# A change to a kernel

A Trainium2 kernel in raw Bass. Each change is traced through the code before it is run; then its result is given, and at the end why.

## The inputs

From the reference program:

~~~python
D_MODEL = 1024
BATCH = 1
SEQ = 512
DEPTH = 2
CHUNK = 64
Q_BLOCK = 128
N_A_LAYERS = DEPTH // 2
N_B_LAYERS = DEPTH - N_A_LAYERS
CONV_WIDTH = 31
D_FF = 4 * D_MODEL
N_HEADS = 8
QK_NOPE_DIM = 128
QK_ROPE_DIM = 64
QK_HEAD_DIM = QK_NOPE_DIM + QK_ROPE_DIM
V_HEAD_DIM = 128
Q_LORA_RANK = 384
KV_LORA_RANK = 256
ROPE_BASE = 10000.0
RMS_EPS = 1e-6
LN_EPS = 1e-5
DEPTH_2 = 1
DN_HEADS = 4
DN_HEAD_DIM = 128
DN_WIDTH = DN_HEADS * DN_HEAD_DIM
DN_QKV_WIDTH = 3 * DN_WIDTH
DN_CONV = 4
DN_CHUNK = 64
SWA_HEADS = 8
SWA_KV_HEADS = 2
SWA_HEAD_DIM = 64
SWA_GROUP = SWA_HEADS // SWA_KV_HEADS
SWA_WIDTH = SWA_HEADS * SWA_HEAD_DIM
SWA_KV_WIDTH = SWA_KV_HEADS * SWA_HEAD_DIM
WINDOW = 128
SWA_BLOCK = 128
REL_BUCKETS = 32
REL_MAX_DIST = 128
N_BRANCHES = 2
D_FF_2 = ((8 * D_MODEL // 3 + 255) // 256) * 256
D_IN = DN_QKV_WIDTH + DN_WIDTH + 2 * DN_HEADS + SWA_WIDTH + 2 * SWA_KV_WIDTH + N_BRANCHES * D_MODEL
EPS = 1e-6
_drawn_inputs = setup_inputs
def setup_inputs(seed=0):
    out = dict(first_inputs(seed))
    for name, value in second_inputs(seed + 1).items():
        if name != "x":
            out[name + "_2"] = value
    return out
def setup_inputs(seed=0):
    import zlib
    import numpy as np
    out = dict(_drawn_inputs(seed))
    spreads = {}
    factors = {'conv_b_pw1': 2.763,
     'conv_ln_b': 2.687,
     'mla_q_norm_g': 3.72,
     'attn_norm_2': 8.0,
     'dn_out_norm_2': 8.0,
     'swa_q_norm_2': 8.0,
     'swa_k_norm_2': 8.0,
     'swa_sinks_2': 200.0,
     'rel_bias_2': 23.291,
     'ffn_norm_2': 7.877}
    for name, (base, spread) in spreads.items():
        noise = np.random.default_rng([zlib.crc32(name.encode()), seed]).standard_normal(out[name].shape)
        drawn = base * np.exp(spread * noise) if base else spread * noise
        out[name] = __import__('jax').numpy.asarray(drawn.astype(out[name].dtype))
    for name, factor in factors.items():
        out[name] = (out[name] * factor).astype(out[name].dtype)
    return out
~~~

## The kernel

This version passes the check below. Parts that the changes do not touch are left out, as marked.

~~~python
import math
from contextlib import ExitStack
import concourse.bass as bass
from concourse import mybir
from concourse.alu_op_type import AluOpType as ALU
F32 = mybir.dt.float32
F32R = mybir.dt.float32r
ACT = mybir.ActivationFunctionType
AX_X = mybir.AxisListType.X
P = 128
SEQ = 512
TT = SEQ // P
D = 1024
DT = D // P
D_FF = 4096
FF_BLOCKS = D_FF // D
# ... lines 17 to 100 left out
def build(nc, A, out):
    ctx = ExitStack()
    with ctx:
# ... lines 104 to 115 left out
        Y = sb("Y", [P, DT, SEQ])
# ... lines 117 to 120 left out
        RS = sb("RS", [P, SEQ])
# ... lines 122 to 124 left out
        ps = ctx.enter_context(nc.psum_tensor("ps", [P, 8, SEQ], F32))
        SUMS, ROOT, SHIFT, REST_MEAN = 4, 5, 0, 3
# ... lines 127 to 155 left out
        dn_square = (E[:, 5, :], RS[:, :])
# ... lines 157 to 224 left out
        shift_summed, shift_ready, tile_shifted, products_shifted, rest_summed, rest_squared, var_ready, centred = map(
            sem, ("shift_summed", "shift_ready", "tile_shifted", "products_shifted", "rest_summed", "rest_squared", "var_ready",
                  "centred"))
        mean_ready, rest_centred = sem("mean_ready"), sem("rest_centred")
# ... lines 229 to 284 left out
        def rs_pair(tok=slice(0, SEQ)):
            return RS[:, tok].unsqueeze(1).to_broadcast([P, 2, tok.stop - tok.start])
# ... lines 287 to 301 left out
        def _(sp):
# ... lines 303 to 324 left out
            for c, n in runs(2, N_CHUNK, (START["pw2"] + 2, START["ffn_1"] + 4)
                              + tuple(range(START["ffn_0"] + 4, START["ffn_0"] + 5 + SW_H)) + tuple(range(START["side"] + 4, START["side"] + 13))):
                if START["side"] + 4 <= c < START["side"] + 12:
                    j = c - START["side"] - 4
                    emptied(sp, START["side"] + j)
                    sp.dma_start(branch_scratch.ap()[j], RS[:, :]).then_inc(branch_stored, 16)
# ... lines 331 to 365 left out
        def _(pool):
            def rest(c, h=0):
# ... lines 368 to 371 left out
                pool.tensor_tensor(wlo[:, p, 0:w], wraw[:, p, 0:w], whi[:, p, 0:w],
                                   ALU.subtract).then_inc(lo_ready, 1)
            def add_products(j, h=0):
                for i in range(1, POOL_TAPS):
# ... lines 376 to 378 left out
                    pool.tensor_tensor(pool_sum[j % 2], product[0] if i == 1 else pool_sum[j % 2], product[i],
                                       ALU.add).then_inc(products_added, 1)
# ... lines 381 to 389 left out
            def shift(j):
                pool.wait_ge(conv_ready, j + 1)
                pool.tensor_tensor(Y[:, j, :], Y[:, j, :], RS[:, :], ALU.subtract).then_inc(tile_shifted, 1)
# ... lines 393 to 399 left out
            pool.tensor_tensor(pool_sum[1], pool_sum[1], RS[:, :], ALU.subtract).then_inc(products_shifted, 1)
# ... lines 401 to 403 left out
            pool.wait_ge(mean_ready, 1)
            for j in range(DT // 2, DT):
                pool.tensor_tensor(Y[:, j, :], Y[:, j, :], RS[:, :], ALU.subtract).then_inc(rest_centred, 1)
            def out_rest():
# ... lines 408 to 411 left out
                pool.tensor_tensor(wlo[:, p, 0:CW // 2], wraw[:, p, 0:CW // 2], whi[:, p, 0:CW // 2],
                                   ALU.subtract).then_inc(out_lo, 1)
                pool.wait_ge(hi_ready, c + 1)
                pool.tensor_tensor(wlo[:, p, CW // 2:CW], wraw[:, p, CW // 2:CW], whi[:, p, CW // 2:CW],
                                   ALU.subtract).then_inc(lo_ready, 1)
# ... lines 417 to 433 left out
        def _(act):
# ... lines 435 to 439 left out
            def head(c, h=0):
# ... lines 441 to 447 left out
                act.activation(whi[:, p, 0:w], wraw[:, p, 0:w], ACT.Copy).then_inc(hi_ready, 1)
# ... lines 449 to 465 left out
            def split_heads(name, dst, n=8, j0=0):
                for j in range(j0, j0 + n):
                    act.wait_ge(root_read, READS0[name] + j + 1)
                    act.activation(dst(j), NT[:, (SPLIT0[name] + j) % 2, :], ACT.Copy).then_inc(split_hi, 1)
            def root_table():
                act.preload_act_table_set("natural_log_exp_and_others")
            def boundary(i):
# ... lines 473 to 481 left out
                def post_root_of(half):
                    act.wait_ge(post_summed, 2 * i + half + 1)
                    step(act.activation(POST[half], POST[half], ACT.Ln, scale=1.0 / D, bias=eps_rms))
                    act.activation(POST[half], POST[half], ACT.Exp, scale=-0.5).then_inc(post_root, 1)
                def high(s, j, half):
                    (name, at, hi, _), hi_sem, _, _ = pre_norms(i)[s]
                    act.wait_ge(resid_half, DT * i + DT // 2 * half + j // 2 + 1)
                    act.activation(hi[:, j, TOK[half]], resid[:, j, TOK[half]], ACT.Copy,
# ... lines 490 to 495 left out
                for m in range(2):
# ... lines 497 to 503 left out
                    if m == 0 and i == MIX0:
                        act.wait_ge(rel_summed, 1)
                        act.activation(rel_rows, ps[0:SW_H, 6, 0:RELW], ACT.Copy).then_inc(rel_copied, 1)
# ... lines 507 to 530 left out
            def pre_root_of(i):
                act.wait_ge(pre_summed, i + 1)
                sums = ps[:, PRE_SUMS[i], :]
                step(act.activation(sums, sums, ACT.Ln, scale=1.0 / D, bias=eps_rms))
                act.activation(RS[:, :], sums, ACT.Exp, scale=-0.5).then_inc(pre_root, 1)
# ... lines 536 to 543 left out
            def first_weights(c, half):
# ... lines 545 to 547 left out
                return act.activation(whi[:, c, w], wraw[:, c, w], ACT.Copy)
            first_weights(0, 0).then_inc(first_hi, 1)
            root("mix0_pre", D, eps_rms)
# ... lines 551 to 554 left out
            first_weights(1, 1).then_inc(hi_ready, 1)
            split_heads("mix0_pre", lambda j: xh[:, j, :], 2, 6)
            act.wait_ge(vecs_loaded, 16)
            act.wait_ge(ones_loaded, 16)
            act.preload_act_table_set("sigmoid_and_others")
            c0 = START["pw1"]
            def tap_weights(j, h=0):
                if not isinstance(h, int) or j + 2 * h >= 2:
                    act.wait_ge(pe_taps_done, h * 2 + (j - 1))
                for k in range(PE_TAPS):
                    ins = act.activation(diag[j % 2][k], ident, ACT.Copy, scale=tap(k, j, h))
                ins.then_inc(diag_ready, 1)
            def sigmoid(j, h=0):
                multiplied(act, c0 + j, h)
                bias_ = (vec("b_pw1", DT + 2 * h + j) if isinstance(h, int) else
                         PV[:, bass.ds(h * 2 + (VEC["b_pw1"] + DT + j), 1)])
                act.activation(SQ[:, j % 2, :], ps[:, 2 * (j % 2) + 1, :], ACT.Sigmoid,
                               bias=bias_).then_inc(gate_ready, 1)
            def conv_products(j, h=0):
                gated(act, j, h)
                for i in range(POOL_TAPS):
                    if i >= 4:
                        act.wait_ge(products_added, h * (2 * POOL_TAPS - 2) +
                                    (j * (POOL_TAPS - 1) + max(1, i - 4)))
                    elif i == 0 and not (isinstance(h, int) and j == 0):
                        act.wait_ge(products_added, h * (2 * POOL_TAPS - 2) + j * (POOL_TAPS - 1))
                    src = shifted(PE_TAPS + i, j, h)
                    act.activation(product[i].unsqueeze(1), src.unsqueeze(1) if isinstance(h, int) else src, ACT.Copy,
                                   scale=tap(PE_TAPS + i, j, h)).then_inc(products_scaled, 1)
            tap_weights(0)
            tap_weights(1)
            for i in range(LAST_TAPS):
                act.activation(last_diag[i], ident, ACT.Copy, scale=tap(PE_TAPS + POOL_TAPS + i, 1, DT // 2 - 1))
            sigmoid(0)
            head(c0 + 2)
            conv_products(0)
            sigmoid(1)
            head(c0 + 3)
            conv_products(1)
            with act.Fori(1, DT // 2 - 1) as h:
                for j in range(2):
                    tap_weights(j, h)
                    sigmoid(j, h)
                    head(c0 + j + 2, h)
                    conv_products(j, h)
            for j in range(2):
                tap_weights(j, DT // 2 - 1)
                if j:
                    act.wait_ge(shift_summed, 1)
                    step(act.activation(ps[:, SHIFT, :], ps[:, SHIFT, :], ACT.Copy, scale=1.0 / P))
                    act.activation(RS[:, :], ps[:, SHIFT, :], ACT.Copy).then_inc(shift_ready, 1)
                sigmoid(j, DT // 2 - 1)
                head(c0 + j + DT)
                conv_products(j, DT // 2 - 1)
            root_table()
            for j in range(DT):
                if j < DT - 1:
                    act.wait_ge(tile_shifted, j + 1)
                else:
# ... lines 614 to 621 stand in the diff
            base = SPLIT0["ln"]
            for j in range(DT):
                act.wait_ge(root_read, READS0["ln"] + j + 1)
                if j >= 2:
                    act.wait_ge(split_done, base + j - 1)
                step(act.activation(NT[:, (base + j) % 2, :], Y[:, j, :], ACT.Silu,
                                    scale=vec("ln_g", j), bias=vec("ln_b", j)))
                act.activation(hh[:, j, :], NT[:, (base + j) % 2, :], ACT.Copy).then_inc(split_hi, 1)
            root_table()
            c0 = START["pw2"]
            boundary(MIX0)
            def ffn(layer):
                c0 = START[f"ffn_{layer}"]
                def block_of(b, n=8):
                    for j in range(n):
                        c = c0 + j
                        p = c % 2
                        first = isinstance(b, int) and b == 0
                        if j < 4:
                            emptied(act, c, b * 4)
                            if first and j == 1:
                                head(c + 2)
                            if not isinstance(b, int) or 4 * b + j >= 2:
                                act.wait_ge(hidden_ready, b * 4 + (16 * layer + j - 1))
                            t = Z[:, 2 * p:2 * p + 2, :]
                            act.activation(hh[:, 2 * j:2 * j + 2, :], t, ACT.Square)
                            act.activation(Z[:, 4 + 2 * p:6 + 2 * p, :], t, ACT.Square).then_inc(hidden_sq, 1)
                        if not (first and j < 2):
                            head(c + 2, b * 4)
                head(c0 + 2)
                pre_root_of(2 * layer)
                block_of(0)
                with act.Fori(1, FF_BLOCKS - 1) as b:
                    block_of(b)
                block_of(FF_BLOCKS - 1, 4)
                boundary(2 * layer + 1)
            ffn(0)
            def copy_pair(c, dst):
                multiplied(act, c)
                act.activation(dst, ps[:, pair(c):pair(c) + 2, :], ACT.Copy).then_inc(pair_free[c % 2], 1)
            pre_root_of(FFN0)
            c0 = START["latent"]
            emptied(act, c0)
            for j in range(2):
                square("kv", E[:, j, :], j)
            head(c0 + 3)
            root("kv", KV_LORA, eps_rms)
            split_heads("kv", lambda j: xh[:, j, :], 2)
            emptied(act, c0 + 1)
            square("q", E[:, 3, :], 0)
            head(c0 + 4)
            emptied(act, c0 + 2)
            square("q", E[:, 4, :], 1)
            c = START["uk"]
            copy_pair(c, Z[:, 0:2, :])
            head(c + 2)
            square("q", E[:, 5, :], 2)
            copy_pair(c + 1, Z[:, 2:4, :])
            head(c + 3)
# ... lines 681 to 692 left out
            for m in range(4):
                c = START["uv"] + m
                multiplied(act, c)
                act.activation(V[:, :, m * 256:(m + 1) * 256],
                               ps[:, pair(c):pair(c) + 2, :].rearrange("p b (t n) -> p (b t) n", n=256),
                               ACT.Copy).then_inc(pair_free[c % 2], 1)
# ... lines 699 to 702 left out
            def attend(n_keys, scale, group, dst):
                def back(it):
# ... lines 705 to 708 left out
                    act.activation(SQ[:, it % 2, 0:nk], ps[:, TURN[it % 2], 0:nk], ACT.Copy).then_inc(probs_back, 1)
                def output(g):
                    act.wait_ge(pv_done, group * (g + 1))
                    act.activation(dst(g), ps[:, OUTPUT[g % 2], :], ACT.Copy).then_inc(split_hi, 1)
# ... lines 713 to 749 left out
            act.activation(sv_tok.rearrange("p (b t n) -> p b t n", t=2, n=P), sv_ba[:, :, :, 0:P],
                           ACT.Copy).then_inc(pair_free[c % 2], 1)
# ... lines 752 to 759 left out
            def decays():
                act.wait_ge(decay_summed, 1)
                act.activation(cols("cum"), ps[:, STAT, 0:16], ACT.Copy)
# ... lines 763 to 774 left out
            def unit_back(u):
# ... lines 776 to 778 left out
                act.activation(unit_halves(SQ[:, u % 2, :], u), unit_halves(ps[:, UNIT_TURN, :], u),
                               ACT.Copy).then_inc(probs_back, 1)
            def unit_output(j):
                act.wait_ge(pv_done, UNIT0 + 4 * (j + 1))
                act.activation(hh[:, 4 + j, :], ps[:, UNIT_OUT, :], ACT.Copy).then_inc(split_hi, 1)
            def z_copy(s):
# ... lines 785 to 789 left out
                act.activation(Z[:, s, :], ps[:, slot_bank(s), :], ACT.Copy).then_inc(
# ... lines 791 to 834 left out
            def copy_out(n):
                r = other_rows(n)
                act.wait_ge(o_ready, n + 1)
                act.activation(out_tile(n // 2)[r], by_head(ps[r, WS, :]), ACT.Copy).then_inc(o_copied, 1)
            def norm_out(t):
# ... lines 840 to 847 left out
                for h in range(DN_H):
                    ins = act.activation(out_tile(t)[:, h, :], out_tile(t)[:, h, :], ACT.Copy,
                                         scale=col("ba", DN_H * t + h))
                ins.then_inc(out_scaled, 1)
            def side_sigmoid(j):
                act.wait_ge(side_clamped, j + 1)
                step(act.activation(RS[:, :], RS[:, :], ACT.Exp, scale=-1.0))
                step(act.activation(RS[:, :], RS[:, :], ACT.Ln, bias=1.0))
                act.activation(RS[:, :], RS[:, :], ACT.Exp, scale=-1.0).then_inc(side_gated, 1)
            for t in range(TT):
# ... lines 858 to 867 left out
                for h in range(DN_H):
                    k, hp = DN_H * t + h, slice(h * P, (h + 1) * P)
                    act.activation(kbe[:, hp], ps[:, K_TOK, hp], ACT.Copy, scale=col("beta_exp", k))
                    act.activation(k_rev(t)[:, h, :], ps[:, K_TOK, hp], ACT.Copy, scale=col("rev_exp", k))
                    ins = act.activation(vb_u(t)[:, h, :], ps[:, V_TOK, hp], ACT.Copy, scale=col("beta", k))
# ... lines 873 to 876 left out
                act.activation(a_turn, ps[:, A_TURN, :], ACT.Copy).then_inc(at_ready, 1)
# ... lines 878 to 885 left out
                act.activation(state_w[par], by_head(ps[:, W_BANK, :]), ACT.Copy).then_inc(w_copied, 1)
                act.wait_ge(u_ready, t + 1)
                act.activation(vb_u(t), by_head(ps[:, U_BANK, :]), ACT.Copy).then_inc(u_copied, 1)
# ... lines 889 to 899 left out
            def out_weights():
# ... lines 901 to 903 left out
                act.activation(whi[:, p, 0:CW // 2], wraw[:, p, 0:CW // 2], ACT.Copy).then_inc(out_hi, 1)
                act.activation(whi[:, p, CW // 2:CW], wraw[:, p, CW // 2:CW], ACT.Copy).then_inc(hi_ready, 1)
            merge_gates(0)
            for i in range(DN_H):
                act.wait_ge(gated_ready, i + 1)
                act.activation(hh[:, 4 + i, :], ps[:, OUT_TURN + i, :], ACT.Copy).then_inc(split_hi, 1)
# ... lines 910 to 912 left out
            for m in range(4):
# ... lines 914 to 920 left out
                act.activation(xh[:, 2 * m:2 * m + 2, :], ps[:, pair(c):pair(c) + 2, :], ACT.Copy).then_inc(merged_hi, 1)
# ... lines 922 to 924 left out
            def out_boundary():
# ... lines 926 to 932 left out
                def high(j, half):
                    added(j // 2, half)
                    act.activation(hi[:, j, TOK[half]], resid[:, j, TOK[half]], ACT.Copy,
# ... lines 936 to 959 left out
            for c0, n, k0 in gated_blocks():
                for j in range(n):
# ... lines 962 to 968 left out
                    act.activation(in_form(c, hh[:, j, :]), value, ACT.Copy).then_inc(hidden_hi, 1)
# ... lines 970 to 973 left out
        def _(dve):
# ... lines 975 to 981 left out
            def norm_split(name, src, gain, hi, lo, n=8, between=None, ahead_of_last_low=None):
# ... lines 983 to 986 left out
                def rest(j):
                    dve.wait_ge(split_hi, base + j + 1)
                    dve.tensor_tensor(lo(j), NT[:, (base + j) % 2, :], hi(j), ALU.subtract).then_inc(split_done, 1)
# ... lines 990 to 1001 left out
            def weights_low(c):
# ... lines 1003 to 1006 left out
                dve.tensor_tensor(wlo[:, p, 0:w], wraw[:, p, 0:w], whi[:, p, 0:w], ALU.subtract).then_inc(lo_ready, 1)
            def boundary(i, full, evacuate):
# ... lines 1009 to 1019 left out
                def add(m, half):
                    dve.wait_ge(scaled, 2 * DT * i + DT * half + 2 * m + 2)
                    r = resid[:, 2 * m:2 * m + 2, TOK[half]]
                    dve.tensor_tensor(r, r, Y[:, 2 * m:2 * m + 2, TOK[half]], ALU.add).then_inc(resid_half, 1)
                def low(s, j, half):
                    (name, at, hi, lo), hi_sem, lo_sem, base = pre_norms(i)[s]
                    dve.wait_ge(hi_sem, base + DT * half + j + 1)
                    dve.scalar_tensor_tensor(out=lo[:, j, TOK[half]], in0=resid[:, j, TOK[half]], scalar=vec(name, at + j),
                                             in1=hi[:, j, TOK[half]], op0=ALU.mult,
                                             op1=ALU.subtract).then_inc(lo_sem, 1)
                for m in range(2):
# ... lines 1031 to 1035 left out
                    ins = dve.tensor_tensor(NT[:, m, :], SQ[:, 0, :], SQ[:, 1, :], ALU.add)
                    if m:
                        step(ins)
                        ins = dve.tensor_tensor(presum, NT[:, 0, :], NT[:, 1, :], ALU.add)
# ... lines 1040 to 1043 left out
                for n in range(2):
                    ins = dve.tensor_tensor(presum[:, TOK[0]], presum[:, TOK[0]], sq_half[:, n, :], ALU.add)
# ... lines 1046 to 1055 left out
                add(0, 0)
                add(1, 0)
# ... lines 1058 to 1062 left out
                add(2, 0)
# ... lines 1064 to 1068 left out
                add(3, 0)
# ... lines 1070 to 1076 left out
                for m in range(2):
                    scale(2 * m, 1)
                    scale(2 * m + 1, 1)
                    add(m, 1)
                for m in range(2):
# ... lines 1082 to 1085 left out
                    add(m + 2, 1)
# ... lines 1087 to 1091 left out
                for half in range(2):
                    dve.wait_ge(pre_sq, DT * i + DT // 2 * (half + 1))
                    for n in (4, 2, 1):
                        ins = dve.tensor_tensor(Z[:, 0:n, TOK[half]], Z[:, 0:n, TOK[half]], Z[:, n:2 * n, TOK[half]],
                                                ALU.add)
# ... lines 1097 to 1106 left out
            for m in range(1, DT // 2):
                dve.wait_ge(squares_ready, 2 * m + 2)
                step(dve.tensor_tensor(Y[:, 0:2, :], Y[:, 0:2, :], Y[:, 2 * m:2 * m + 2, :], ALU.add))
            dve.tensor_tensor(Y[:, 0, :], Y[:, 0, :], Y[:, 1, :], ALU.add).then_inc(squares_added, 1)
            dve.wait_ge(vecs_loaded, 16)
            def first_weights_low(c, w, ready, done):
                ready()
                dve.tensor_tensor(wlo[:, c, w], wraw[:, c, w], whi[:, c, w], ALU.subtract).then_inc(done, 1)
# ... lines 1115 to 1122 left out
            def gate(j, h=0):
# ... lines 1124 to 1129 left out
                dve.scalar_tensor_tensor(out=dst, in0=ps[:, 2 * at:2 * at + 1, :], scalar=bias_,
                                         in1=SQ[:, at:at + 1, :], op0=ALU.add, op1=ALU.mult).then_inc(pair_free[at], 1)
            def tap_add(j, h, chain, m, done, taps=DVE_TAPS, shifted_sum=False):
# ... lines 1133 to 1136 left out
                x = shifted(k, j, h)
                if isinstance(h, int):
                    x = x.unsqueeze(1)
                was = acc
                if m:
                    dve.wait_ge(taps_done, done)
                elif chain == 0:
                    dve.wait_ge(pe_taps_done, h * 2 + (j + 1))
                elif shifted_sum:
                    dve.wait_ge(products_shifted, 1)
                    was = pool_sum[at].unsqueeze(1)
                else:
                    dve.wait_ge(products_added, h * (2 * POOL_TAPS - 2) + (j + 1) * (POOL_TAPS - 1))
                    was = pool_sum[at].unsqueeze(1)
                last = chain and m == taps - even - 1
                dve.scalar_tensor_tensor(out=NT[:, at:at + 1, :] if last else acc, in0=x, scalar=tap(k, j, h), in1=was,
                                         op0=ALU.mult, op1=ALU.add).then_inc(taps_done, 1)
            def tile_sum(j, h, done):
                at = j % 2
                dve.wait_ge(taps_done, done)
                t = 2 * h + j if isinstance(h, int) else h * 2 + j
                summed = Y[:, t:t + 1, :] if isinstance(h, int) else Y[:, bass.ds(t, 1), :]
                b_dw = vec("b_dw", t) if isinstance(h, int) else PV[:, bass.ds(h * 2 + (VEC["b_dw"] + j), 1)]
                dve.scalar_tensor_tensor(out=summed, in0=ps[:, TAP_BANK[at]:TAP_BANK[at] + 1, :],
                                         in1=NT[:, at:at + 1, :], op0=ALU.add, op1=ALU.add,
                                         scalar=b_dw).then_inc(conv_ready, 1)
            def end_and_begin(j, h, n):
                for m in range(HALF_CHAIN):
                    tap_add(j - 1, h, 1, HALF_CHAIN + m, n + (2 * m - 1))
                    tap_add(j, h, 0, m, n + 2 * m)
                tile_sum(j - 1, h, n + (2 * HALF_CHAIN - 1))
            def middle(j, h, n, first, last):
                for m in range(first, last):
                    tap_add(j, h, 1, m, n + (2 * m - 1))
                    tap_add(j, h, 0, HALF_CHAIN + m, n + 2 * m)
            gate(0)
            evens = 2 * HALF_CHAIN - 1
            for m in range(evens):
                tap_add(0, 0, 0, m, m)
            gate(1)
            for m in range(HALF_CHAIN):
                tap_add(0, 0, 1, m, evens + m)
            tap_add(0, 0, 0, evens, evens)
            begun = 3 * HALF_CHAIN
            with dve.Fori(0, DT // 2 - 1) as h:
                for j in range(1, 3):
                    n = h * (2 * DVE_TAPS) + (begun + (j - 1) * DVE_TAPS)
                    end_and_begin(j, h, n)
                    middle(j, h, n + 2 * HALF_CHAIN, 0, 1)
                    gate(j + 1, h)
                    middle(j, h, n + 2 * HALF_CHAIN, 1, HALF_CHAIN)
            j, h, left = 1, DT // 2 - 1, DVE_TAPS - LAST_TAPS
            n = begun + (DT - 2) * DVE_TAPS
            for m in range(HALF_CHAIN):
                tap_add(0, h, 1, HALF_CHAIN + m, n + m - (m == 0))
            n += HALF_CHAIN
            tile_sum(0, h, n)
            tap_add(1, h, 0, 0, n, left)
            for m in range(left // 2):
                tap_add(1, h, 0, m + 1, n + max(2 * m, 1), left)
# ... lines 1197 to 1211 stand in the diff
                    if j < DT // 2:
                        dve.wait_ge(centred, j + 1)
# ... lines 1214 to 1221 stand in the diff
                                      ALU.subtract).then_inc(split_done, 1)
            def out_of(m, half, c):
                return Y[:, 2 * m:2 * m + 2, TOK[half]], half_bank(c, half)
            def mix_boundary(i):
                def full(m):
                    c = LAST[i] - 3 + m
                    if i == MIX0:
                        for n in range(2):
                            ins = dve.tensor_scalar(Y[:, 2 * m + n, :], ps[:, pair(c) + n, :], vec("b_pw2", 2 * m + n),
                                                    None, ALU.add)
                        return ins
                    return dve.tensor_copy(Y[:, 2 * m:2 * m + 2, :], ps[:, pair(c):pair(c) + 2, :])
                def half_of(m, half):
                    c = LAST[i] - 3 + m
                    if i == MIX0:
                        for n in range(2):
                            ins = dve.tensor_scalar(Y[:, 2 * m + n, TOK[half]], half_bank(c, half)[:, n, :],
                                                    vec("b_pw2", 2 * m + n), None, ALU.add)
                        return ins
                    y, x = out_of(m, half, c)
                    return dve.tensor_copy(y, x)
                boundary(i, full, half_of)
            def ffn(layer):
                c0 = START[f"ffn_{layer}"]
                def block_of(b, n=8):
                    for j in range(n):
                        c = c0 + j
                        p = c % 2
                        multiplied(dve, c, b * 4)
                        if j < 4:
                            t = Z[:, 2 * p:2 * p + 2, :]
                            if isinstance(b, int) and b == 0 and j < 2:
                                for half in range(2):
                                    ins = dve.scalar_tensor_tensor(out=t[:, :, TOK[half]], in0=half_bank(c, half),
                                                                   scalar=0.0, in1=rs_pair(TOK[half]), op0=ALU.max,
                                                                   op1=ALU.mult)
                            else:
                                ins = dve.scalar_tensor_tensor(out=t, in0=ps[:, 2 * p:2 * p + 2, :], scalar=0.0,
                                                               in1=rs_pair(), op0=ALU.max, op1=ALU.mult)
                            ins.then_inc(pair_free[p], 1)
                            dve.wait_ge(hidden_sq, b * 4 + (16 * layer + j + 1))
                            dve.tensor_tensor(hl[:, 2 * j:2 * j + 2, :], Z[:, 4 + 2 * p:6 + 2 * p, :],
                                              hh[:, 2 * j:2 * j + 2, :], ALU.subtract).then_inc(hidden_ready, 1)
                        else:
                            y = Y[:, 2 * (j - 4):2 * (j - 4) + 2, :]
                            if isinstance(b, int) and b == 0:
                                ins = dve.tensor_copy(y, ps[:, 2 * p:2 * p + 2, :])
                            else:
                                ins = dve.tensor_tensor(y, y, ps[:, 2 * p:2 * p + 2, :], ALU.add)
                            ins.then_inc(pair_free[p], 1)
                def full(m):
                    c = c0 + 28 + m
                    y, x = Y[:, 2 * m:2 * m + 2, :], ps[:, pair(c):pair(c) + 2, :]
                    return dve.tensor_tensor(y, y, x, ALU.add)
                def half_of(m, half):
                    y, x = out_of(m, half, c0 + 28 + m)
                    return dve.tensor_tensor(y, y, x, ALU.add)
                dve.wait_ge(pre_root, 2 * layer + 1)
                block_of(0)
                with dve.Fori(1, FF_BLOCKS - 1) as b:
# ... lines 1282 to 1309 left out
            def rope(r, src, dsts):
# ... lines 1311 to 1313 left out
                for n, (dst, p) in enumerate(dsts):
                    ins = dve.tensor_tensor(dst, NT[p, 0, :], NT[p, 1, :], ALU.add)
# ... lines 1316 to 1322 left out
            def attend(n_keys, group, name):
                def output(g):
                    dve.wait_ge(split_hi, SPLIT0[name] + g + 1)
                    dve.tensor_tensor(hl[:, g, :], ps[:, OUTPUT[g % 2], :], hh[:, g, :],
                                      ALU.subtract).then_inc(split_done, 1)
# ... lines 1328 to 1388 left out
            def unit_begin(u):
# ... lines 1390 to 1392 left out
                step(dve.scalar_tensor_tensor(out=scores, in0=scores, scalar=SW_D ** -0.5,
                                              in1=bias[:, 2 * j:2 * j + 2, 2 * P - unit_keys(u):2 * P],
                                              op0=ALU.mult, op1=ALU.add))
# ... lines 1396 to 1400 left out
            def unit_finish(u):
                dve.wait_ge(probs_ready, UNIT0 + u + 1)
                for h in range(2):
                    ins = dve.tensor_scalar(unit_col("row_sum", u, h), unit_col("row_sum", u, h),
                                            unit_col("sink_exp", u, h), None, ALU.add)
# ... lines 1406 to 1412 left out
            def unit_low(j):
                dve.wait_ge(split_hi, SPLIT0["swa"] + j + 1)
                dve.tensor_tensor(hl[:, 4 + j, :], ps[:, UNIT_OUT, :], hh[:, 4 + j, :],
                                  ALU.subtract).then_inc(split_done, 1)
            def dn_tap(s, back):
# ... lines 1418 to 1420 left out
                if back:
                    dve.wait_ge(dn_taps_done, 3 * s + back)
                    ins = dve.scalar_tensor_tensor(out=dst, in0=src, scalar=w, in1=dst, op0=ALU.mult, op1=ALU.add)
# ... lines 1424 to 1442 left out
            dve.tensor_tensor(by_bank("dt_in"), sv_ba[:, :, :, P + DN_H:P + 2 * DN_H],
                              cols("dt_bias").unsqueeze(1).unsqueeze(1).to_broadcast([P, 2, 2, DN_H]),
                              ALU.add).then_inc(softplus_in, 1)
# ... lines 1446 to 1450 left out
            for s in range(1, SLOTS):
# ... lines 1452 to 1459 left out
                if s == 1:
                    dve.wait_ge(softplus_out, 1)
                    step(dve.scalar_tensor_tensor(out=soft_sum, in0=cols("dt_in"), scalar=0.0, in1=soft_sum,
                                                  op0=ALU.max, op1=ALU.add))
# ... lines 1464 to 1484 left out
            def new_values(n):
# ... lines 1486 to 1489 left out
                dve.tensor_tensor(by_head(v_new[n % 2][r, :]), vb_u(n // 2)[r], by_head(ps[r, WS, :]),
                                  ALU.subtract).then_inc(new_ready, 1)
            def new_state(n):
                dve.wait_ge(sum_ready, n + 1)
                for h in range(DN_H):
                    hp = slice(h * P, (h + 1) * P)
                    ins = dve.scalar_tensor_tensor(out=state[:, hp], in0=state[:, hp],
                                                   scalar=col("state_decay", n // 2 % 2 * 8 + 2 * h + n % 2),
                                                   in1=ps[:, STATE, hp], op0=ALU.mult, op1=ALU.add)
# ... lines 1499 to 1505 left out
            def clamp_gate(j):
# ... lines 1507 to 1509 left out
                dve.tensor_scalar(RS[:, :], ps[:, SIDE_GATE, :], -80.0, None, ALU.max).then_inc(side_clamped, 1)
            def branch_term(j):
# ... lines 1512 to 1514 left out
                dve.tensor_tensor(RS[:, :], ps[:, SIDE_TERM, :], RS[:, :], ALU.mult).then_inc(pair_free[c % 2], 1)
            for t in range(TT):
# ... lines 1517 to 1522 left out
                for h in range(DN_H):
                    hp = slice(h * P, (h + 1) * P)
                    dve.scalar_tensor_tensor(out=a_mat[:, hp], in0=ps[:, ROWS, hp], scalar=col("cum", DN_H * t + h),
                                             in1=const("decay_mask"), op0=ALU.subtract, op1=ALU.add)
                    ins = dve.scalar_tensor_tensor(out=qk[par][:, hp], in0=ps[:, ROWS, hp],
                                                   scalar=col("cum", DN_H * t + h), in1=const("decay_mask_t"),
                                                   op0=ALU.subtract, op1=ALU.add)
# ... lines 1530 to 1546 left out
                dve.tensor_tensor(Y[:, 6:8, 0:HALF].rearrange("p g (h n) -> p g h n", n=P),
                                  ident.unsqueeze(1).unsqueeze(1).to_broadcast([P, 2, 2, P]),
                                  level_mask.rearrange("p (g h n) -> p g h n", g=2, n=P), ALU.subtract)
# ... lines 1550 to 1552 left out
                dve.tensor_tensor(Y[:, 6:8, HALF:SEQ].rearrange("p g (h n) -> p g h n", n=P),
                                  ident.unsqueeze(1).unsqueeze(1).to_broadcast([P, 2, 2, P]),
                                  turn_mask.rearrange("p (g h n) -> p g h n", g=2, n=P), ALU.subtract).then_inc(level_t, 2)
# ... lines 1556 to 1558 left out
                for lv in range(1, 6):
# ... lines 1560 to 1567 left out
                    for g in range(2):
                        dve.wait_ge(level_qr, 10 * t + 2 * lv + g - 1)
                        part = slice(0 if lv < 5 else HALF, SEQ)
                        dve.tensor_tensor(inverse[g][:, part], inverse[g][:, part], ps[:, LEVEL_QR[g], part],
                                          ALU.subtract).then_inc(level_t, 1)
# ... lines 1573 to 1587 left out
            def gated_rest(i):
                dve.wait_ge(split_hi, SPLIT0["dn"] + i + 1)
                dve.tensor_tensor(hl[:, 4 + i, :], ps[:, OUT_TURN + i, :], hh[:, 4 + i, :],
                                  ALU.subtract).then_inc(split_done, 1)
# ... lines 1592 to 1600 left out
            for m in range(4):
# ... lines 1602 to 1607 left out
                dve.tensor_tensor(term, term, branch_pair[m], ALU.add).then_inc(merged_ready, 1)
                dve.wait_ge(merged_hi, m + 1)
                dve.tensor_tensor(xl[:, 2 * m:2 * m + 2, :], term, xh[:, 2 * m:2 * m + 2, :],
                                  ALU.subtract).then_inc(pair_free[p], 1)
            def add_output(c, m):
                multiplied(dve, c)
                r = resid[:, 2 * m:2 * m + 2, :]
                dve.tensor_tensor(r, r, ps[:, pair(c):pair(c) + 2, :], ALU.add).then_inc(pair_free[c % 2], 1)
            def out_boundary():
                last = LAST[OUT]
                (name, at, hi, lo), hi_sem, lo_sem, base = pre_norms(OUT)[0]
                def add_half(m, half):
# ... lines 1620 to 1625 left out
                    dve.tensor_tensor(r, r, half_bank(c, half), ALU.add).then_inc(
                        pair_free[c % 2] if half else resid_half, 1)
                def low(j, half):
                    dve.wait_ge(hi_sem, base + DT * half + j + 1)
                    dve.scalar_tensor_tensor(out=lo[:, j, TOK[half]], in0=resid[:, j, TOK[half]], scalar=vec(name, at + j),
                                             in1=hi[:, j, TOK[half]], op0=ALU.mult,
                                             op1=ALU.subtract).then_inc(lo_sem, 1)
# ... lines 1633 to 1645 left out
                for half in range(2):
                    dve.wait_ge(pre_sq, DT * OUT + 4 + 2 * half)
                    for n in (4, 2, 1):
                        ins = dve.tensor_tensor(Z[:, 0:n, TOK[half]], Z[:, 0:n, TOK[half]], Z[:, n:2 * n, TOK[half]],
                                                ALU.add)
# ... lines 1651 to 1655 left out
            for c0, n, k0 in gated_blocks():
                for j in range(n):
                    c = c0 + j
                    gate, value = gate_and_value(c)
                    root, scaled_value = in_form(c, RS[:, :]), in_form(c, Z[:, 2 + c % 2, :])
# ... lines 1661 to 1668 left out
                    dve.tensor_tensor(in_form(c, hl[:, j, :]), value, in_form(c, hh[:, j, :]),
                                      ALU.subtract).then_inc(pair_free[c % 2], 1)
# ... lines 1671 to 1673 left out
        def _(pe):
# ... lines 1675 to 1764 left out
                    project_half(last + 2, half, hi, lo, second=sets[1][0][2:] if two else None,
                                 second_need=need(1, half) if two else None,
                                 midway=((1, 0), pre_sums) if half and not two else None)
                return pre_sums
            def operand(name):
                return lambda k: pe.wait_ge(split_done, SPLIT0[name] + k + 1)
            def project_tokens(c, k_tiles, n_out, need=None, hooks={}):
                start_chunk(c)
                p = c % 2
                per_bank = 2
                for t in range(TT):
                    dst = ps[:, 2 * p + t // per_bank, (t % per_bank) * n_out:(t % per_bank + 1) * n_out]
                    if t in hooks:
                        hooks[t]()
                    for k in range(k_tiles):
                        if need and t == 0:
                            need(k)
                        for q, (xt, wt) in enumerate(((xh, whi), (xh, wlo), (xl, whi))):
                            ins = pe.matmul(dst, xt[:, k, t * P:(t + 1) * P], wt[:, p, k * n_out:(k + 1) * n_out],
                                            start=k == 0 and q == 0, stop=k == k_tiles - 1 and q == 2)
                ins.then_inc(chunk_done, 1)
            pe.wait_ge(ones_loaded, 16)
            pe.wait_ge(squares_added, 1)
            pe.matmul(ps[:, SUMS, :], ones, Y[:, 0, :], start=True, stop=True).then_inc(squares_summed, DT)
            c0 = START["pw1"]
            ready = operand("mix0_pre")
            def first_need(k):
                if k == 0:
                    pe.wait_ge(first_lo, 1)
                if k == DT // 2:
                    pe.wait_ge(lo_ready, 1)
                ready(k)
            project(c0, xh, xl, need=first_need, start=False)
            def taps(j, h=0, more=0):
                at = j % 2
                pe.wait_ge(diag_ready, h * 2 + (j + 1))
                gated(pe, j, h)
                if 2 * h + j >= 2:
                    pe.wait_ge(conv_ready, 2 * h + j - 1)
                weights = [(k, diag[at][k]) for k in range(PE_TAPS)]
                weights += [(PE_TAPS + POOL_TAPS + i, last_diag[i]) for i in range(more)]
                for n, (k, w) in enumerate(weights):
                    ins = pe.matmul(ps[:, TAP_BANK[at], :], w, shifted(k, j, h), start=n == 0,
                                    stop=n == len(weights) - 1)
                ins.then_inc(pe_taps_done, 1)
            def shift_sums():
                pe.wait_ge(conv_ready, 1)
                pe.matmul(ps[:, SHIFT, :], ones, Y[:, 0, :], start=True, stop=True).then_inc(shift_summed, 1)
            for j in range(DT - 1):
                project(c0 + 1 + j, xh, xl, hooks={(0, 4): lambda: taps(j % 2, j // 2),
                                                   (1, 2): shift_sums if j == DT - 2 else lambda: None})
            taps(1, DT // 2 - 1, LAST_TAPS)
            pe.wait_ge(pair_free[1], DT // 2)
            def rest_sum(j):
                if j < DT - 1:
                    pe.wait_ge(tile_shifted, j + 1)
                else:
                    pe.wait_ge(conv_ready, DT)
                return pe.matmul(ps[:, REST_MEAN, :], ones, Y[:, j, :], start=j == 0, stop=j == DT - 1)
            def rest_square(j):
# ... lines 1825 to 1837 stand in the diff
            project(c0, hh, hl, need=operand("ln"))
            def distance_bias():
                pe.wait_ge(rows_loaded, 64)
                pe.wait_ge(rel_ones, 1)
                pe.wait_ge(onehot_loaded, 16)
                pe.matmul(ps[0:SW_H, 6, 0:RELW], small[0:BUCKETS + 1, COLS["rel"][0]:COLS["rel"][1]], onehot, start=True,
                          stop=True).then_inc(rel_summed, 1)
            project(c0 + 1, hh, hl, hooks={(0, 2): distance_bias})
            boundary(MIX0, hh, hl)
            def ffn(layer):
                c0 = START[f"ffn_{layer}"]
                def block_of(b, first=0, n=8):
                    for j in range(first, 4):
                        project(c0 + j, xh, xl, b * 4)
                    for j in range(4, n):
                        project(c0 + j, hh, hl, b * 4, need=(lambda k: pe.wait_ge(
                            hidden_ready, b * 4 + (16 * layer + k // 2 + 1)) if k % 2 == 0 else None)
                            if j == 4 else None)
                block_of(0, 2)
                with pe.Fori(1, FF_BLOCKS - 1) as b:
                    block_of(b)
                block_of(FF_BLOCKS - 1, 0, 6)
                return boundary(2 * layer + 1, hh, hl)
            latent_sums = ffn(0)
            c = START["latent"]
            pe.wait_ge(lo_ready, c + 3)
            project(c + 2, hh, hl, hooks={(0, 4): latent_sums, (1, 2): lambda: stats("kv")}, start=False,
                    bank=LATENT_BANK)
            def turn_rope(r):
                if r == 0:
                    emptied(pe, START["uq"])
                if r == 2:
                    emptied(pe, START["uq"] + 1)
                if r >= 1:
                    pe.wait_ge(roped, r)
                pe.matmul(ps[:, 6 + (r + 1) % 2, :], rotate, SQ[:, r, :] if r < 2 else rope_raw[:, r - 2, :],
                          start=True, stop=True).then_inc(rotated, 1)
            for m in range(4):
                project(START["uk"] + m, xh, xl, k_tiles=2, need=operand("kv") if m == 0 else None)
                if m == 1:
                    stats("q")
                    emptied(pe, c + 2)
                    pe.wait_ge(tables_loaded, 16)
                    pe.matmul(ps[:, 6, :], rotate, E[:, 2, :], start=True, stop=True).then_inc(rotated, 1)
            turns = {2: {(0, 1): lambda: turn_rope(0), (1, 1): lambda: turn_rope(1)},
                     3: {(1, 0): lambda: turn_rope(2)}, 4: {(0, 2): lambda: turn_rope(3)}}
            for m in range(6):
                project(START["uq"] + m, xh, xl, k_tiles=3, k0=2, need=operand("q") if m == 0 else None,
                        hooks=turns.get(m, {}))
            for m in range(4):
                project_tokens(START["uv"] + m, 2, 256)
            for m in range(2):
                emptied(pe, START["wo"] - 1 - m)
            pe.wait_ge(roped, 5)
            pe.wait_ge(root_ready, STAGE_NO["q"] + 1)
            pe.wait_ge(root_read, READS0["q"] + 3)
            def attend(n_keys, group, name, score, values):
                def scores(it):
                    if it >= 4:
                        pe.wait_ge(probs_scaled, it - 3)
# ... lines 1898 to 2227 left out
def pack(inputs):
# ... lines 2229 to 2238 left out
    for j in range(8):
        put(c + j, beside(w[:, j * P:(j + 1) * P], w[:, D + j * P:D + (j + 1) * P]))
# ... lines 2241 to 2244 left out
    for layer in range(2):
        c = START[f"ffn_{layer}"]
        w1, w2 = a["w_ff1"][layer], a["w_ff2"][layer]
        for b in range(FF_BLOCKS):
            for j in range(4):
                put(c + 8 * b + j, w1[:, b * D + j * 256:b * D + (j + 1) * 256])
                put(c + 8 * b + 4 + j, w2[b * D:(b + 1) * D, j * 256:(j + 1) * 256])
# ... lines 2252 to 2270 left out
    for j in range(DT):
        g = 2824 + D + j * P
# ... lines 2273 to 2339 left out
def kernel(**inputs):
# ... lines 2341 to 2349 left out
    return np.ascontiguousarray(got.transpose(2, 1, 0).reshape(1, SEQ, D))
~~~

## The check

Each version is built for the chip and then run in the instruction-level simulator with its race detector on. The run must end, and the outputs must be finite and agree with the reference within bounds. A version can fail by a data race, a semaphore race, a deadlock, NaN or inf, wrong values, a read of memory that it has not written, or a refusal by the build. The simulator fills memory that was never written with NaN and refuses most reads of bytes that still belong to an earlier tile. The race detector takes semaphore waits and drains, with what follows from them, as order. Queue order serves between TensorE's matmuls and transposes, except in the row-tile case below; on another engine it does not order a compute instruction's write after an earlier compute instruction's read, whatever the distance. It also counts as data races, when nothing orders them, two engines on one PSUM bank and 32-partition quadrant, reads included; two matmuls from different row tiles of one tiling mode into one bank and quadrant; and two Pool instructions in which different Q7 cores both read or both write the same 16 partitions, the cores being counted from each operand's start partition. A wait on an engine's compute instruction covers its earlier compute instructions. Most reads of SBUF or PSUM bytes last written under another tensor's name are refused, padding included.

## Change 1, to the kernel above

~~~diff
--- before.py
+++ after.py
@@ -614,8 +614,8 @@
                     act.wait_ge(conv_ready, DT)
                 square("ln", Y[:, j, :], j)
             act.wait_ge(rest_summed, 1)
+            act.activation(RS[:, :], ps[:, REST_MEAN, :], ACT.Copy, scale=1.0 / D).then_inc(mean_ready, 1)
             act.activation(NT[:, 0, :], ps[:, REST_MEAN, :], ACT.Square, scale=1.0 / D).then_inc(rest_squared, 1)
-            act.activation(RS[:, :], ps[:, REST_MEAN, :], ACT.Copy, scale=1.0 / D).then_inc(mean_ready, 1)
             act.wait_ge(var_ready, 1)
             step(act.activation(ps[:, ROOT, :], ps[:, SUMS, :], ACT.Ln, bias=eps_ln))
             act.activation(ps[:, ROOT, :], ps[:, ROOT, :], ACT.Exp, scale=-0.5).then_inc(root_ready, 1)
@@ -1197,15 +1197,14 @@
                 tap_add(1, h, 1, m, n + 2 * m + 1, left, True)
             tile_sum(1, h, n + left)
             def centre(j):
-                dve.scalar_tensor_tensor(out=Y[:, j, :], in0=ps[:, REST_MEAN, :], scalar=-1.0 / D, in1=Y[:, j, :],
-                                         op0=ALU.mult, op1=ALU.add).then_inc(centred, 1)
+                dve.tensor_tensor(Y[:, j, :], Y[:, j, :], RS[:, :], ALU.subtract).then_inc(centred, 1)
+            dve.wait_ge(mean_ready, 1)
+            centre(0)
             dve.wait_ge(rest_squared, 1)
             dve.wait_ge(squares_summed, SQUARES0["ln"] + DT)
             dve.scalar_tensor_tensor(out=ps[:, SUMS, :], in0=ps[:, SUMS, :], scalar=1.0 / D, in1=NT[:, 0, :],
                                      op0=ALU.mult, op1=ALU.subtract).then_inc(var_ready, 1)
-            dve.wait_ge(mean_ready, 1)
-            for j in range(DT // 2 - 1):
-                centre(j)
+            centre(1)
             take_root("ln")
             for j in range(DT + 1):
                 if j < DT:
@@ -1214,8 +1213,8 @@
                     else:
                         dve.wait_ge(rest_centred, j - DT // 2 + 1)
                     dve.tensor_tensor(Y[:, j, :], Y[:, j, :], ps[:, ROOT, :], ALU.mult).then_inc(root_read, 1)
-                    if j == 0:
-                        centre(DT // 2 - 1)
+                    if j < 2:
+                        centre(j + 2)
                 if j >= 1:
                     dve.wait_ge(split_hi, SPLIT0["ln"] + j)
                     dve.tensor_tensor(hl[:, j - 1, :], NT[:, (SPLIT0["ln"] + j - 1) % 2, :], hh[:, j - 1, :],
@@ -1825,13 +1824,14 @@
                 at = SQUARES0["ln"] + j
                 pe.wait_ge(squares_ready, at + 1)
                 pe.matmul(ps[:, SUMS, :], ones, SQ[:, at % 2, :], start=j == 0, stop=j == DT - 1).then_inc(squares_summed, 1)
-            for j in range(DT - 2):
+            for j in range(3):
                 rest_sum(j)
             pe.wait_ge(conv_ready, DT - 1)
-            for j in range(DT - 2):
+            for j in range(3):
                 rest_square(j)
-            rest_sum(DT - 2)
-            rest_square(DT - 2)
+            for j in range(3, DT - 1):
+                rest_sum(j)
+                rest_square(j)
             rest_sum(DT - 1).then_inc(rest_summed, 1)
             rest_square(DT - 1)
             c0 = START["pw2"]
~~~

### Trace

1. The hunks.
- Hunk 1, ScalarE: the Copy of bank 3 (`REST_MEAN`) into `RS` (`mean_ready`) now precedes the Square of bank 3 into `NT[:, 0, :]` (`rest_squared`).
- Hunk 2, VectorE: `centre(j)` becomes `Y[j] - RS` in SBUF instead of reading bank 3. The `mean_ready` wait and `centre(0)` move above the waits on `rest_squared` and `squares_summed`. `centre(1)` follows the variance instruction on bank 4 (`SUMS`). `centre(2)` leaves this block.
- Hunk 3, VectorE: `centre(j + 2)` runs after the root multiplies for j = 0 and 1 (bank 5, `ROOT`).
- Hunk 4, TensorE: `rest_sum` (bank 3) and `rest_square` (bank 4, `SQ`) are interleaved from j = 3 onwards.

2. Hunk 1. Both instructions stand behind `act.wait_ge(rest_summed, 1)`, so TensorE's last write to bank 3 is complete. Does the earlier write of `RS` overtake Pool's reads of the shift value? TensorE's `rest_sum(j)` waits `tile_shifted >= j + 1` for j = 0..6. The `pool_sum[1]` subtraction is covered by `products_shifted`, then the DVE tap chain, then `conv_ready = 8`, then `rest_sum(7)`. All of it lies under `rest_summed`.

The write of `NT[:, 0, :]` follows `tile_sum`'s read of it through `conv_ready` in the same way. Its reader keeps `dve.wait_ge(rest_squared, 1)`.

3. Bank 3. After the change VectorE no longer reads it, so only ScalarE reads and TensorE writes remain. The next TensorE writer is a later `project`, gated by `operand("ln")` on `split_done`. That increment follows `var_ready`, which follows `rest_squared`, which covers both ScalarE reads. No collision arises here.

4. Values and legality of `centre`. `RS` holds bank 3 × 1/1024, an exact scaling by a power of two, so `Y - RS` equals the old `-1/D × sum + Y`. The operands are two fp32 SBUF inputs of [128, 512], both starting at partition 0, which is legal for VectorE. `RS` is written under its own name before `mean_ready`.

5. Count of `centred`. The DVE order is `centre(0)`, variance, `centre(1)`, `take_root("ln")`, multiply 0, `centre(2)`, multiply 1, `centre(3)`, and so on.
- j = 0 waits `centred >= 1`, given by `centre(0)`.
- j = 1 waits 2, given by `centre(1)`.
- j = 2 waits 3, issued on trip 0.
- j = 3 waits 4, issued on trip 1.
- j = 4..7 wait `rest_centred` 1..4 from Pool.

The total is four increments, all from one engine, in index order, each issued before its wait.

6. Does `centre(0)` overwrite `Y[:, 0, :]` before its readers finish? Before the change it stood behind `squares_summed >= SQUARES0["ln"] + 8`; now only `mean_ready` precedes it. After its `tile_sum` write, `Y[0]` has these accesses by other engines:
- Pool's `shift(0)`, covered by `tile_shifted` through `rest_summed`.
- TensorE's `shift_sums` and `rest_sum(0)`, covered by `rest_summed`, an increment on a later matmul.
- ScalarE's `square("ln", Y[:, 0, :], 0)`, issued before the Copy that increments `mean_ready`. A wait on an engine's compute instruction covers its earlier compute instructions, so all eight squares are covered.

`rest_square` reads `SQ`, not `Y`. The same wait covers `centre(1..3)`.

7. Later write of `RS`. VectorE now reads `RS` up to `centre(3)`. The next printed writer is `pre_root_of(0)` in `ffn(0)`: `act.activation(RS[:, :], sums, ACT.Exp, scale=-0.5)`. Before it, the Silu loop waits `root_read >= READS0["ln"] + j + 1` up to j = 7. Multiply 7 is a later VectorE instruction than `centre(3)`, so that wait covers the four reads. The bodies of ScalarE's `boundary` are partly left out, but they also come after the Silu loop.

VectorE and Pool now read `RS` at the same time. The Trainium skill, "SBUF — State Buffer", states that a VectorE instruction with two SBUF inputs and a GpSimd instruction that reads SBUF take the shared port in turn. That is a stall, and these two reads of `RS` in SBUF are no race.

8. Hunk 4, accumulation groups. Bank 3 gets `start` at j = 0 and `stop` at j = 7; so does bank 4. The Trainium skill, "PSUM — Partial Sum Buffer", states that a starting matmul clears the bits only in its own bank, so interleaving the two groups is harmless. The coverage is sums 0,1,2, squares 0,1,2, then pairs 3,4,5,6, then sum 7 and square 7: each index once, in rising order.

9. Is bank 4's first write still ordered? Bank 4 may also be a `TAP_BANK`; the definition is left out. `pe.wait_ge(conv_ready, DT - 1)` still stands before `rest_square(0)`, so `tile_sum` for tiles 0..6 has finished reading its tap bank. The squares before that wait number none in both versions. Tile 7 reads `TAP_BANK[1]`, and `rest_square(0)` preceded `conv_ready = 8` before the change too. The tap chain that wrote this bank for tile 6 precedes its `tile_sum`.

Did the removed waits `tile_shifted >= 4..6` protect squares 0..2? They order Pool's `Y` and `RS` accesses. The squares read `SQ` behind `squares_ready` and write bank 4, which no printed Pool line touches and which Pool cannot reach.

Bank 3's first write, `rest_sum(0)`, keeps `pe.wait_ge(pair_free[1], DT // 2)` ahead of it.

10. Deadlock? ScalarE's `square(j)` uses `SQ[at % 2]`. Its body is left out; the alternating slots imply that it needs `rest_square(j - 2)`.
- `rest_square(0..2)` need `tile_shifted >= 3`, `conv_ready >= 7` and squares 0..2. These needs are a subset of the old ones.
- `rest_sum(3)` needs `tile_shifted >= 4` after `rest_square(2)`. Does `shift(3)` depend on anything later on TensorE? It waits `conv_ready >= 4`, and in the old order six shifts completed before any `rest_square`. It therefore needs none of them.
- Trip 5: `rest_sum(5)` needs shift 5, and `rest_square(5)` needs square 5, which needs shift 5 and `rest_square(3)`, already issued.
- Trip 6: the order is unchanged from before.
- `rest_sum(7)` needs `conv_ready = 8`, and `rest_square(7)` needs square 7, which precedes `act.wait_ge(rest_summed, 1)`.

On VectorE, `mean_ready` needs `rest_summed`, which needs `tile_sum(1, 3)`, issued earlier on that queue. No cycle forms.

11. Neighbours on VectorE. `centre(0)` shares no bytes with the variance instruction (bank 4, `NT[0]`). `centre(2)` writes `Y[2]` beside multiply 0 on `Y[0]`, and `centre(3)` writes `Y[3]` beside the `hl[:, 0]` write. The earlier `tile_sum` write of each `Y[j]` is ordered through `conv_ready`, Pool's shift and `rest_summed`. Whether `hl` aliases `Y` is left out. `centre(3)` completes before multiply 3, by its `centred` wait.

12. Weighing. No race, wait cycle or change of value follows from the printed lines. The riskiest new access is `centre(0)` writing `Y[:, 0, :]` ahead of the `squares_summed` wait. It is closed by `dve.wait_ge(mean_ready, 1)`, whose increment sits on a ScalarE instruction after all squares and after `rest_summed`. The version should pass.

Verdict before the run: it passes the check (chance of passing: 88 in 100).

### Result

The version passed the check. It also gave the right result on a Trainium2 chip.

## Why change 1 passed

A near version failed with a data race:

~~~text
PsumBankConflict: PSUM bank conflict (core 0): Activation READ(ps) and the earlier DVE READ(ps) both use PSUM bank 3, partitions 0-31, and nothing orders them: the earlier instruction is DVE instruction #199 and engine Activation is only synchronized with DVE instructions through #198.
[cut]
~~~

From that version to this one:

~~~diff
--- before.py
+++ after.py
@@ -615,6 +615,6 @@
                 square("ln", Y[:, j, :], j)
             act.wait_ge(rest_summed, 1)
+            act.activation(RS[:, :], ps[:, REST_MEAN, :], ACT.Copy, scale=1.0 / D).then_inc(mean_ready, 1)
             act.activation(NT[:, 0, :], ps[:, REST_MEAN, :], ACT.Square, scale=1.0 / D).then_inc(rest_squared, 1)
-            act.activation(RS[:, :], ps[:, REST_MEAN, :], ACT.Copy, scale=1.0 / D).then_inc(mean_ready, 1)
             act.wait_ge(var_ready, 1)
             step(act.activation(ps[:, ROOT, :], ps[:, SUMS, :], ACT.Ln, bias=eps_ln))
@@ -1198,7 +1198,6 @@
             tile_sum(1, h, n + left)
             def centre(j):
-                dve.scalar_tensor_tensor(out=Y[:, j, :], in0=ps[:, REST_MEAN, :], scalar=-1.0 / D, in1=Y[:, j, :],
-                                         op0=ALU.mult, op1=ALU.add).then_inc(centred, 1)
-            dve.wait_ge(rest_summed, 1)
+                dve.tensor_tensor(Y[:, j, :], Y[:, j, :], RS[:, :], ALU.subtract).then_inc(centred, 1)
+            dve.wait_ge(mean_ready, 1)
             centre(0)
             dve.wait_ge(rest_squared, 1)
@@ -1206,6 +1205,5 @@
             dve.scalar_tensor_tensor(out=ps[:, SUMS, :], in0=ps[:, SUMS, :], scalar=1.0 / D, in1=NT[:, 0, :],
                                      op0=ALU.mult, op1=ALU.subtract).then_inc(var_ready, 1)
-            for j in range(1, DT // 2 - 1):
-                centre(j)
+            centre(1)
             take_root("ln")
             for j in range(DT + 1):
@@ -1216,6 +1214,6 @@
                         dve.wait_ge(rest_centred, j - DT // 2 + 1)
                     dve.tensor_tensor(Y[:, j, :], Y[:, j, :], ps[:, ROOT, :], ALU.mult).then_inc(root_read, 1)
-                    if j == 0:
-                        centre(DT // 2 - 1)
+                    if j < 2:
+                        centre(j + 2)
                 if j >= 1:
                     dve.wait_ge(split_hi, SPLIT0["ln"] + j)
~~~

The exposed place is `centre(0)`, moved ahead of the waits on `rest_squared` and `squares_summed`. In the passing kernel `centre` read `ps[:, REST_MEAN, :]`, bank 3, and was protected by those waits and `mean_ready`, which covered both ScalarE reads of the bank.

The near version kept that read and put only `dve.wait_ge(rest_summed, 1)` before `centre(0)`. That orders VectorE after TensorE's write, not against ScalarE, which the same `rest_summed` releases to read bank 3. The message reports an Activation read and DVE instruction #199 unordered on bank 3; the VectorE read is `centre(0)`, which follows the `tile_sum` that ScalarE's wait on `conv_ready` covers, and the Activation read is ScalarE's Square or Copy of the bank.

The deciding rule comes from the check and the message: two engines on one bank and quadrant must be ordered, reads included. The Trainium skill, "PSUM — Partial Sum Buffer", states what such reads do on trn2 when they happen at the same time: they raise `PSUM_COLLISION` and mostly return wrong data. The near version on a chip: not run.

This version makes `centre` compute `Y[:, j, :] - RS[:, :]` in SBUF, so the printed VectorE lines of this stage no longer touch bank 3. `dve.wait_ge(mean_ready, 1)` orders the read of `RS` after ScalarE's Copy. It also covers ScalarE's earlier `square("ln", ...)` reads of `Y`, which `centre` overwrites.

The trace in hindsight. The forecast was right. Step 3 decided it by seeing that VectorE no longer reads bank 3; step 6 closed the early `centre(0)` with `mean_ready`.

Steps 9, 10 and 11 rested on left-out lines: the value of `TAP_BANK`, the body of `square`, and whether `hl` overlaps `Y`. Step 3 leaned on the unprinted `project` for the next writer of bank 3, and on the unprinted `take_root` reading nothing there. The pass with the race detector on settles these for the check: no race, no wait cycle. The separate chip run gave the right result.

To carry over. When a VectorE instruction that reads a PSUM bank is moved ahead of its waits in raw Bass, list every other engine's access to that bank, reads included: a wait on the matmul's semaphore does not order two readers that it releases together. If the value is taken from an SBUF copy instead, check that the wait covers the copying instruction and that it also covers earlier readers of the tile being overwritten.
